# A change to a kernel

A Trainium2 kernel in Tile for eight cores. Each change is traced through the code before it is run; then its result is given, and at the end why.

## The inputs

From the reference program:

~~~python
D_MODEL = 1024
BATCH = 1
SEQ = 512
DEPTH = 2
GROUP_WIDTH = D_MODEL // 4
N_GROUP_HEADS = 4
HEAD_DIM = GROUP_WIDTH // N_GROUP_HEADS
SC_KERNEL = 3
CF_KERNEL = 31
FFN_KERNEL = 3
MOBA_BLOCK = 256
MOBA_TOPK = 3
QUERY_BLOCK = 128
ROPE_THETA = 500000.0
ROPE_DIM = HEAD_DIM // 4
MLA_Q_RANK = 3 * GROUP_WIDTH // 2
MLA_KV_RANK = GROUP_WIDTH // 2
MLA_NOPE_DIM = HEAD_DIM
MLA_ROPE_DIM = HEAD_DIM // 2
MLA_V_DIM = HEAD_DIM
D_FF = ((8 * D_MODEL // 3 + 127) // 128) * 128
EPS = 1e-6
NEG = -1e30
SC_COLS = 3 * GROUP_WIDTH
CF_COLS = 2 * GROUP_WIDTH
MOBA_COLS = 3 * GROUP_WIDTH
MLA_COLS = MLA_Q_RANK + MLA_KV_RANK + MLA_ROPE_DIM
IN_COLS = SC_COLS + CF_COLS + MOBA_COLS + MLA_COLS
SPLITS = (SC_COLS, SC_COLS + CF_COLS, SC_COLS + CF_COLS + MOBA_COLS)
MIX_WIDTH = 4 * GROUP_WIDTH
kernel_name = "hybrid_parallel_conv_moba_mla_block"
_drawn_inputs = setup_float32
def setup_float32(seed: int = 0) -> dict:
    key = jax.random.key(0)
    ks = jax.random.split(key, 20)
    f32 = jnp.float32
    def nrm(k, shape, scale):
        return jax.random.normal(k, shape, f32) * scale
    def gain(k, shape):
        return 1.0 + 0.02 * jax.random.normal(k, shape, f32)
    L = DEPTH
    return {
        "x": jax.random.normal(ks[0], (BATCH, SEQ, D_MODEL), f32),
        "norm_mix_pre": gain(ks[1], (L, D_MODEL)),
        "norm_mix_post": gain(ks[2], (L, D_MODEL)),
        "norm_ffn_pre": gain(ks[3], (L, D_MODEL)),
        "norm_ffn_post": gain(ks[4], (L, D_MODEL)),
        "w_in": nrm(ks[5], (L, D_MODEL, IN_COLS), D_MODEL ** -0.5),
        "conv_a": nrm(ks[6], (L, SC_KERNEL, GROUP_WIDTH), SC_KERNEL ** -0.5),
        "conv_b": nrm(ks[7], (L, CF_KERNEL, GROUP_WIDTH), CF_KERNEL ** -0.5),
        "conv_b_bias": nrm(ks[8], (L, GROUP_WIDTH), 0.01),
        "ln_b_gain": gain(ks[9], (L, GROUP_WIDTH)),
        "ln_b_bias": nrm(ks[10], (L, GROUP_WIDTH), 0.01),
        "mla_q_norm": gain(ks[11], (L, MLA_Q_RANK)),
        "mla_kv_norm": gain(ks[12], (L, MLA_KV_RANK)),
        "w_uq": nrm(ks[13], (L, MLA_Q_RANK, N_GROUP_HEADS * (MLA_NOPE_DIM + MLA_ROPE_DIM)), MLA_Q_RANK ** -0.5),
        "w_ukv": nrm(ks[14], (L, MLA_KV_RANK, N_GROUP_HEADS * (MLA_NOPE_DIM + MLA_V_DIM)), MLA_KV_RANK ** -0.5),
        "w_out": nrm(ks[15], (L, MIX_WIDTH, D_MODEL), MIX_WIDTH ** -0.5),
        "w_ffn_up": nrm(ks[16], (L, D_MODEL, 2 * D_FF), D_MODEL ** -0.5),
        "conv_ffn": nrm(ks[17], (L, FFN_KERNEL, 2 * D_FF), FFN_KERNEL ** -0.5),
        "w_ffn_down": nrm(ks[18], (L, D_FF, D_MODEL), D_FF ** -0.5),
    }
def setup_float32(seed=0):
    import zlib
    import numpy as np
    out = dict(_drawn_inputs(seed))
    spreads = {}
    factors = {'norm_ffn_post': 3.274,
     'conv_b_bias': 4.33,
     'ln_b_gain': 10.462,
     'ln_b_bias': 35.045,
     'mla_q_norm': 8.0,
     'mla_kv_norm': 8.0}
    for name, (base, spread) in spreads.items():
        noise = np.random.default_rng([zlib.crc32(name.encode()), seed]).standard_normal(out[name].shape)
        drawn = base * np.exp(spread * noise) if base else spread * noise
        out[name] = __import__('jax').numpy.asarray(drawn.astype(out[name].dtype))
    for name, factor in factors.items():
        out[name] = (out[name] * factor).astype(out[name].dtype)
    return out
def setup_inputs():
    return {k: jnp.asarray(v).astype(jnp.bfloat16) for k, v in setup_float32(0).items()}
~~~

## The kernel

This version passes the check below. Parts that the changes do not touch are left out, as marked.

~~~python
import numpy as np
import ml_dtypes
from concourse import bass, mybir
BF = mybir.dt.bfloat16
F32 = mybir.dt.float32
F16 = mybir.dt.float16
ALU = mybir.AluOpType
ACT = mybir.ActivationFunctionType
AX = mybir.AxisListType
G8 = [list(range(8))]
ALLX = ("core_a", "core_b", "hbm")
HEADX = ("core_a", "core_b")
D = 1024
S = 512
# ... lines 15 to 28 left out
def _tables():
# ... lines 30 to 45 left out
    own = [rows[:, s, :].reshape(-1) for s in range(2)]
# ... lines 47 to 51 left out
    for c in range(8):
# ... lines 53 to 55 left out
        qq = own[s][:128]
# ... lines 57 to 60 left out
    tm = np.concatenate([np.stack(mt), np.stack(mq2)], axis=2)
    return dict(
        tf=np.ascontiguousarray(tf).astype(np.float16),
        tm=np.ascontiguousarray(tm).astype(ml_dtypes.bfloat16),
    )
def kernel(tc, ins, outs):
    nc = tc.nc
    V, A, P, T = nc.vector, nc.scalar, nc.gpsimd, nc.tensor
    out = outs[0]
    import contextlib
    es = contextlib.ExitStack()
    with es:
        es.enter_context(tc.manual_schedule())
        cst = es.enter_context(tc.sbuf_pool(name="cst", bufs=1))
        wk = es.enter_context(tc.sbuf_pool(name="wk", bufs=1))
        rot2 = es.enter_context(tc.sbuf_pool(name="rot2", bufs=2))
        pmm = es.enter_context(tc.psum_pool(name="pmm", bufs=4))
        psm = es.enter_context(tc.psum_pool(name="psm", bufs=1))
        pac = es.enter_context(tc.psum_pool(name="pac", bufs=1))
        pwm = es.enter_context(tc.psum_pool(name="pwm", bufs=1))
        def mmt(shape=(128, 512), dt=F32, name="mm"):
            return pmm.tile(list(shape), dt, name=name, tag="mm")
        def acc2(name):
            return [
                pac.tile([128, 512], F32, name=f"{name}{h}", tag=f"ac{h}")[:, 0:256].rearrange("p (j m) -> p j m", j=4)
                for h in range(2)
            ]
        def smt(shape, dt=F32, name="sm"):
            return psm.tile(list(shape), dt, name=name, tag="sm")
        pidS = nc.sync.partition_id()
# ... lines 91 to 96 stand in the diff
        nc.sync.dma_start(out=xin[:], in_=ins["x"][0, :, :])
        stN = cst.tile([16, 128], BF, name="stN")
        nc.scalar.dma_start(out=stN[:], in_=ins["norm_mix_pre"][:, :].rearrange("l (k p) -> (l k) p", p=128))
        stQ = cst.tile([8, 128], BF, name="stQ")
        nc.scalar.dma_start(out=stQ[0:6, :], in_=ins["mla_q_norm"][:, :].rearrange("l (k p) -> (l k) p", p=128))
        nc.scalar.dma_start(out=stQ[6:8, :], in_=ins["mla_kv_norm"][:, :])
        A.preload_act_table_set("natural_log_exp_and_others")
        ident = cst.tile([128, 128], BF, name="ident")
# ... lines 105 to 110 stand in the diff
        stL = cst.tile([4, 256], BF, name="stL")
        stF = cst.tile([12, 352], BF, name="stF")
        ones = cst.tile([128, 128], BF, name="ones")
        V.memset(ones[:], 1.0)
        nJ = cst.tile([128, 128], BF, name="nJ")
        V.memset(nJ[:], -1.0 / 256)
        cen = cst.tile([128, 128], BF, name="cen")
        V.tensor_tensor(out=cen[:], in0=ident[:], in1=nJ[:], op=ALU.add)
        nid = cst.tile([128, 128], BF, name="nid")
        V.tensor_scalar(nid[:], ident[:], -1.0, None, ALU.mult)
# ... lines 121 to 124 left out
        W = []
        for l in range(L):
            w = {}
            w["T"] = cst.tile([128, 8, 3, 128], BF, name=f"wT{l}")
# ... lines 129 to 134 left out
            W.append(w)
        hS = pidS // 2
        def gate(dst, src):
            P.tensor_copy(dst, src)
        def load_m(l):
# ... lines 140 to 162 stand in the diff
            w = W[l]
            V.tensor_copy(w["M"][:, :, 544:560], w["M"][:, :, 528:544])
            V.tensor_copy(w["M"][:, :, 560:576], w["M"][:, :, 512:528])
        def rot_uq(l):
            w = W[l]
            V.tensor_copy(w["UQ"][:, :, 96:112], w["UQ"][:, :, 80:96])
            V.tensor_copy(w["UQ"][:, :, 112:128], w["UQ"][:, :, 64:80])
        def load_out(l):
            w = W[l]
            wo = ins["w_out"][l, :, :]
# ... lines 173 to 177 left out
        def load_up(l):
            w = W[l]
            wu = ins["w_ffn_up"][l, :, :].rearrange("(k p) n -> p k n", p=128)
            nc.sync.dma_start(out=w["U"][:, :, 0:352], in_=wu[:, :, bass.ds(pidS * 352, 352)])
            nc.sync.dma_start(out=w["U"][:, :, 352:704], in_=wu[:, :, bass.ds(pidS * 352 + 2816, 352)])
        def load_down(l):
            w = W[l]
            wd = ins["w_ffn_down"][l, :, :]
            nc.sync.dma_start(out=w["D"][:, 0:2, :], in_=wd[0:256, :].rearrange("(t p) n -> p t n", p=128))
            nc.sync.dma_start(out=w["D"][0:96, 2, :], in_=wd[256:352, :])
        tabf = cst.tile([128, 1920], F16, name="tabf")
        tabm = cst.tile([128, 320], BF, name="tabm")
        def load_tabf():
            nc.sync.dma_start(out=tabf[64:128, :], in_=dr["tf"][bass.ds(pidS, 1), :, :].rearrange("a p f -> (a p) f"))
        kt = tabf[:, 0:1088]
        cq = tabf[:, 1088:1600]
        mq = tabf[:, 1600:1856]
        mr = tabf[:, 1856:1920]
# ... lines 196 to 208 stand in the diff
            T.transpose(out=xtp[:, k, :], in_=xin[:, 128 * k : 128 * k + 128], identity=ident[0:64, 0:64])
        colsN = cst.tile([128, 16], F32, name="colsN")
        tp = smt([128, 16], BF, name="tpn")
        T.transpose(out=tp[:], in_=stN[:], identity=ident[0:16, 0:16])
        V.tensor_copy(colsN[:], tp[:])
        colsQ = cst.tile([128, 8], F32, name="colsQ")
        identh = cst.tile([128, 128], F16, name="identh")
        colsB = cst.tile([128, 48], F32, name="colsB")
        def gcol(n, l):
            t, o = (colsN, 8 * l) if n == 0 else (colsB, 16 * (n - 1) + 8 * l)
            return t[:, o : o + 8].unsqueeze(2).to_broadcast([128, 8, 64])
        xs = rot2.tile([128, 8, 64], BF, name="xs", tag="xs")
# ... lines 221 to 234 stand in the diff
        colsL = cst.tile([128, 2, 4], F32, name="colsL")
        def prep_colsA():
            tp = smt([128, 8], BF, name="tpq")
            T.transpose(out=tp[:], in_=stQ[:], identity=ident[0:8, 0:8])
            V.tensor_copy(colsQ[:], tp[:])
            tp = smt([64, 70], BF, name="tpa")
            T.transpose(out=tp[:], in_=stA[:], identity=ident[0:70, 0:70])
# ... lines 242 to 247 left out
            V.tensor_copy(identh[:], ident[:])
        def prep_late():
            stL2 = cst.tile([4, 2, 128], BF, name="stL2")
            V.tensor_copy(stL2[:].rearrange("q b (r p) -> q b r p", r=8), stL[:].rearrange("q (r b p) -> q b r p", r=8, b=2))
            tp = smt([128, 2, 4], BF, name="tpl")
            for b in range(2):
                T.transpose(out=tp[:, b, :], in_=stL2[:, b, :], identity=ident[0:4, 0:4])
            V.tensor_copy(colsL[:], tp[:])
            tf = smt([128, 3, 12], BF, name="tpf")
            for t in range(3):
                kt_ = 128 if t < 2 else 96
                T.transpose(out=tf[0:kt_, t, :], in_=stF[:, 128 * t : 128 * t + kt_], identity=ident[0:12, 0:12])
# ... lines 260 to 262 left out
            T.transpose(out=tp[:], in_=stB[:], identity=ident[0:48, 0:48])
            V.tensor_copy(colsB[:], tp[:])
        Dg = []
        for l in range(L):
            Dg.append(dict(
                ff=cst.tile([128, 9, 128], BF, name=f"dff{l}"),
                ca=cst.tile([32, 3, 32], BF, name=f"dca{l}"),
# ... lines 270 to 274 left out
                E.tensor_scalar(Dg[l]["ca"][:, tap, :], ident[0:32, 0:32], colsA[0:32, 3 * l + tap : 1 + 3 * l + tap], None, ALU.mult)
            for m in range(8):
                E.tensor_scalar(Dg[l]["cb"][:, m, :], id4[:], colsC[:, l, m : m + 1], None, ALU.mult)
        def prep_ff(l, lo, hi, E):
            for i in range(lo, hi):
                half, t = divmod(i, 3)
# ... lines 281 to 288 left out
        vpad = cst.tile([32, 514], F16, name="vpad")
# ... lines 290 to 294 left out
        Vm = cst.tile([128, 4, 128], BF, name="Vm")
        VM = cst.tile([128, 4, 128], BF, name="VM")
# ... lines 297 to 306 left out
        def warm(n, cols=128):
            for _ in range(n):
                T.matmul(out=wsc[:, 0:cols], lhsT=ident[:], rhs=ones[:, 0:cols], start=True, stop=True)
# ... lines 310 to 318 left out
        class RstdX:
            def __init__(s, x):
                s.x = x
                s.sq = rot2.tile([128, 8, 64], BF, name="sq", tag="sq")
            def square(s, h):
                hs = slice(4 * h, 4 * h + 4)
                A.activation(out=s.sq[:, hs, :], in_=s.x[:, hs, :], func=ACT.Square)
            def sum(s):
                s.ps = smt([128, 64])
                colsum(s.sq, range(8), s.ps[:], 8)
            def keep(s):
                s.v = wk.tile([128, 64], F32, name="ssq")
                V.tensor_copy(s.v[:], s.ps[:])
            def rstd(s):
                r = rot2.tile([128, 64], F32, name="r", tag="r")
                rstd_of(r[:], s.ps[:], 1024)
                return r
        def post(x, yps, n, l, nxt):
# ... lines 337 to 341 left out
            if nxt is not None:
                xa = wk.tile([128, 8, 64], F32, name="xa", tag="xgm0" if nxt[0] else "xgf0")
                V.tensor_tensor(out=xa[:], in0=x[:], in1=gcol(*nxt), op=ALU.mult)
            for h in range(2):
                A.activation(out=sq[:, H[h], :], in_=yps[h], func=ACT.Square)
                V.tensor_tensor(out=yg[:, H[h], :], in0=yps[h], in1=gcol(n, l)[:, H[h], :], op=ALU.mult)
            warm(5)
            colsum(sq, range(0, 4), ps[:], 8)
            warm(3)
# ... lines 351 to 354 left out
            xs = rot2.tile([128, 8, 64], F16 if nxt == (0, 1) else BF, name="xs", tag="xs")
# ... lines 356 to 358 left out
            for h in range(2):
                if nxt is not None:
                    V.tensor_tensor(out=yn[:, H[h], :], in0=yg[:, H[h], :], in1=gcol(*nxt)[:, H[h], :], op=ALU.mult)
            for h in range(2):
                V.tensor_tensor(out=yn[:, H[h], :], in0=yn[:, H[h], :], in1=bc(r[:])[:, H[h], :], op=ALU.mult)
                V.tensor_tensor(out=xs[:, H[h], :], in0=xa[:, H[h], :], in1=yn[:, H[h], :], op=ALU.add)
            if nxt is not None:
                for h in range(2):
# ... lines 367 to 375 stand in the diff
                        xg[h][:], xs[:, 4 * h : 4 * h + 4, :].rearrange("p k m -> p (k m)"),
                        remote_sem=cc.sems[h], repeat="R p f -> S p R f")
                r = rfn()
                inc2 = cc.remote_dma_broadcast_einops(rg[:], r[:], remote_sem=cc.sems[2], repeat="R p f -> S p R f")
                for h in range(2):
                    cc.wait_inc(cc.sems[h], inc, acquire=[xg[h][:]])
                cc.wait_inc(cc.sems[2], inc2, acquire=[rg[:]])
            return xg, rg, r
        def xk(xg, k):
            return xg[k // 4][:, :, 64 * (k % 4) : 64 * (k % 4) + 64]
        offs = [0, 256, 448, 576]
        class Attn:
            def __init__(s, qT, kT, Vt, scale, Y2, ob, rc):
                s.qT, s.kT, s.Vt, s.scale, s.Y2, s.ob = qT, kT, Vt, scale, Y2, ob
                s.diag = wk.tile([128, 2, 128], BF, name=f"diag{ob}")
                s.pT = wk.tile([128, 640], BF, name=f"pT{ob}")
                s.rc = rc
            def smax(s, t):
                N = 256 * (t + 1)
                sp = mmt(name="sp")
                T.matmul(out=sp[:, 0:N], lhsT=s.qT[:, 128 * t : 128 * t + 128], rhs=s.kT[:, 0:N], start=True, stop=False)
                T.matmul(out=sp[:, N - 256 : N], lhsT=ident[:], rhs=mskS, start=False, stop=True)
                m = rot2.tile([128, 1], F32, name="mx", tag="mx")
                V.reduce_max(out=m[:], in_=sp[:, 0:N], axis=AX.X)
                A.activation(out=s.diag[:, t, :], in_=nid[:], func=ACT.Copy, scale=m[:])
            def probs(s, gi):
                g = ((0, 1), (2, 3))[gi]
                st = mmt(name="st")
                g0 = offs[g[0]]
                for kb in g:
# ... lines 406 to 415 stand in the diff
                s.ov = mmt((128, 256), name="ov")
                for kb in range(4):
                    q0 = 64 * kb
                    T.matmul(out=s.ov[:, q0:256], lhsT=s.Vt[:, kb, :], rhs=s.pT[:, offs[kb] : offs[kb] + 256 - q0],
                             start=(kb == 0), stop=(kb == 3))
            def norm(s):
                ob, db = s.ob, 64 - s.ob
                rc = s.rc[ob : ob + 64, :]
                A.activation(out=rc, in_=s.ov[db : db + 64, :], func=ACT.Ln)
                A.activation(out=rc, in_=rc, func=ACT.Exp, scale=-1.0)
# ... lines 426 to 436 stand in the diff
            Ep = {}
            def proj(t, ks):
                if t not in Ep:
                    Ep[t] = mmt()
                for k in ks:
                    T.matmul(out=Ep[t][:].rearrange("p (r m) -> p r m", r=8), lhsT=w["T"][:, k, t, :], rhs=xk(xg, k), start=(k == 0), stop=(k == 7))
            def evict(t):
                e = wk.tile([128, 512], F16, name=f"E{t}")
                V.tensor_tensor(out=e[:], in0=Ep[t][:], in1=rgf, op=ALU.mult)
# ... lines 446 to 453 left out
            def zsum():
                for k in range(3):
                    T.matmul(out=zps[:, 0, :], lhsT=ones[:], rhs=csq[:, k, :], start=(k == 0), stop=(k == 2))
                T.matmul(out=zps[:, 1, :], lhsT=ones[:], rhs=csq[:, 3, :], start=True, stop=True)
# ... lines 458 to 460 left out
            kr = wk.tile([128, 64], F16, name="kr")
            def zgain():
                V.tensor_tensor(out=k1[64:96, :], in0=zm[64:96, 4, :], in1=mr[64:96, :], op=ALU.mult)
                V.tensor_tensor(out=k2[64:96, :], in0=zm[96:128, 4, :], in1=mr[96:128, :], op=ALU.mult)
                V.tensor_tensor(out=zg[:, 0:3, :], in0=zm[:, 0:3, :], in1=colsQ[:, 3 * l : 3 * l + 3].unsqueeze(2).to_broadcast([128, 3, 64]), op=ALU.mult)
                V.tensor_scalar(zg[:, 3, :], zm[:, 3, :], colsQ[:, 6 + l : 7 + l], None, ALU.mult)
            lnq = wk.tile([128, 2, 64], F32, name="lnq")
            rq = wk.tile([128, 2, 64], F32, name="rq")
# ... lines 469 to 479 stand in the diff
                    hs = slice(4 * h, 4 * h + 4)
                    V.tensor_tensor(out=h16[:, hs, :], in0=xgf[:, hs, :], in1=bc(r[:])[:, hs, :], op=ALU.mult)
                rot_in(0)
                prep_colsA()
                prep_conv(0, V)
                warm(10)
                own_down(h16)
                A.activation(out=csq[:], in_=zm[:, 0:4, :], func=ACT.Square)
                warm(6)
# ... lines 489 to 491 left out
                A.activation(out=lnq[:, 0, :], in_=zps[:, 0, :], func=ACT.Ln, scale=1.0 / 384, bias=epsc[:])
                A.activation(out=lnq[:, 1, :], in_=zps[:, 1, :], func=ACT.Ln, scale=1.0 / 128, bias=epsc[:])
            else:
                def rfn():
                    rs.square(0)
                    own_down(xs)
                    A.activation(out=csq[:], in_=zm[:, 0:4, :], func=ACT.Square)
                    rs.square(1)
                    warm(6)
                    zsum()
                    warm(2)
                    rs.sum()
                    zgain()
                    rs.keep()
                    return rs.rstd()
                xg, rg, r = gather_x(xs, rfn, "m", F16)
                rgf = rg[:].rearrange("p r m -> p (r m)")
                proj(1, range(8))
                ms = wk.tile([128, 2, 64], F32, name="ms")
                for i, n in enumerate((384, 128)):
                    V.scalar_tensor_tensor(out=ms[:, i, :], in0=rs.v[:], scalar=n * EPS / 1024, in1=zps[:, i, :], op0=ALU.mult, op1=ALU.add)
                    A.activation(out=lnq[:, i, :], in_=ms[:, i, :], func=ACT.Ln, scale=1.0 / n, bias=eps2[:])
                V.tensor_tensor(out=k1[64:96, :], in0=k1[64:96, :], in1=k2[64:96, :], op=ALU.add)
                V.tensor_tensor(out=kr[64:96, :], in0=k1[64:96, :], in1=r[64:96, :], op=ALU.mult)
            A.activation(out=rq[:], in_=lnq[:], func=ACT.Exp, scale=-0.5)
            m1 = wk.tile([128, 4, 64], F16, name="m1")
# ... lines 518 to 524 left out
            kg = wk.tile([128, 512], F16, name="kg")
            with tc.collective(replica_groups=G8, shared_outs=[mg[:], mkv[:], kg[64:96, :]], sems=1) as cc:
                i1 = cc.remote_dma_broadcast_einops(kg[64:96, :], kr[64:96, :], remote_sem=cc.sems[0], repeat="R p m -> S p (R m)")
                i1 += cc.remote_dma_broadcast_einops(mkv[:], m1[:, 3, :], remote_sem=cc.sems[0], repeat="R p m -> S p (R m)")
                i1 += cc.remote_dma_broadcast_einops(mg[:], m1[:, 0:3, :].rearrange("p k m -> p (k m)"), remote_sem=cc.sems[0], repeat="R p f -> S p R f")
                cc.wait_inc(cc.sems[0], i1, acquire=[mg[:], mkv[:], kg[64:96, :]])
            if l == 0:
                prep_pads()
                rot_uq(0)
                gate(w["O"][0:1, 0, 0:1], mkv[0:1, 0:1])
                load_out(0)
            E2 = evict(1)
            th = wk.tile([128, 512], F32, name="th", tag="yg")
            gl = wk.tile([64, 512], F16, name="gl")
            V.tensor_scalar(gl[32:64, :], E2[32:64, :], -40.0, None, ALU.max)
            A.activation(out=th[32:64, :], in_=gl[32:64, :], func=ACT.Exp, scale=-1.0)
            A.activation(out=th[32:64, :], in_=th[32:64, :], func=ACT.Ln, bias=1.0)
            A.activation(out=th[32:64, :], in_=th[32:64, :], func=ACT.Exp, scale=-1.0)
            E1 = evict(0)
            rk = mmt(name="rk")
            T.matmul(out=rk[64:128, :], lhsT=kt[64:128, 1024:1088], rhs=E2[64:128, :], start=True, stop=True)
            proj(2, range(8))
            rq_ = mmt(name="rqp")
            T.matmul(out=rq_[64:128, :], lhsT=kt[64:128, 1024:1088], rhs=E1[64:128, :], start=True, stop=True)
            t2 = wk.tile([128, 512], BF, name="t2", tag="t2")
            kT = wk.tile([128, 512], F16, name="kT", tag="kT")
            V.tensor_tensor(out=kT[64:128, :], in0=E2[64:128, :], in1=kt[64:128, 0:512], op=ALU.mult)
            V.tensor_tensor(out=t2[64:128, :], in0=rk[64:128, :], in1=kt[64:128, 512:1024], op=ALU.mult)
            V.tensor_tensor(out=kT[64:128, :], in0=kT[64:128, :], in1=t2[64:128, :], op=ALU.add)
            V.tensor_tensor(out=ush[0:32, 30:542], in0=E1[32:64, :], in1=th[32:64, :], op=ALU.mult)
            for j in range(1, 4):
                if j == 3:
                    V.tensor_copy(ush[32 * j : 32 * j + 32, 30 - j : 542 - j], ush[0:32, 30:542])
                else:
                    A.copy(out=ush[32 * j : 32 * j + 32, 30 - j : 542 - j], in_=ush[0:32, 30:542])
            q2 = wk.tile([128, 256], BF, name="q2")
            qT = wk.tile([128, 256], F16, name="qT")
            V.tensor_tensor(out=own256(qT[64:128, :]), in0=own(E1[64:128, :]), in1=own256(cq[64:128, 0:256]), op=ALU.mult)
            V.tensor_tensor(out=own256(q2[64:128, :]), in0=own(rq_[64:128, :]), in1=own256(cq[64:128, 256:512]), op=ALU.mult)
            V.tensor_tensor(out=qT[64:128, :], in0=qT[64:128, :], in1=q2[64:128, :], op=ALU.add)
            E3 = evict(2)
            qp = mmt(name="qp")
            for j in range(3):
                T.matmul(out=qp[:].rearrange("p (r m) -> p r m", r=8), lhsT=w["UQ"][:, j, :], rhs=mg[:, :, 64 * j : 64 * j + 64], start=(j == 0), stop=(j == 2))
            kp = mmt(name="kp")
            T.matmul(out=kp[0:64, :], lhsT=w["UKV"][:, 0:64], rhs=mkv[:], start=True, stop=True)
            A.copy(out=kg[0:64, :], in_=kp[0:64, :])
# ... lines 572 to 584 stand in the diff
            Y1b = wk.tile([64, 512], F16, name="Y1b")
            A.activation(out=Y1b[32:64, :], in_=cp2[32:64, :], func=ACT.Identity, bias=colsA[32:64, 68 + l : 69 + l])
            y1b = wk.tile([128, 2, 64], F16, name="y1b")
            with tc.collective(replica_groups=G8, shared_outs=[y1b[:]], sems=1) as cc:
                i1 = cc.remote_dma_broadcast_einops(y1b[:], Y1b[32:64, :], remote_sem=cc.sems[0], rearrange="R (a p) (S m) -> S (R p) a m", sizes=dict(a=2))
# ... lines 590 to 634 stand in the diff
            rstd_of(rl[:], lps, 256)
            xz = wk.tile([128, 2, 64], F32, name="xz")
            tl = wk.tile([128, 2, 64], F32, name="tl")
            for a in range(2):
                V.scalar_tensor_tensor(out=xz[:, a, :], in0=xc[:, a, :], scalar=colsL[:, a, l : l + 1], in1=rl[:], op0=ALU.mult, op1=ALU.mult)
# ... lines 640 to 642 left out
            ma.norm()
            A.activation(out=tl[:], in_=tl[:], func=ACT.Exp, scale=-1.0)
            ml.norm()
            y2g = wk.tile([128, 8, 32], F16, name="y2g")
            with tc.collective(replica_groups=G8, shared_outs=[y2g[:]], sems=1) as cc:
                i1 = cc.remote_dma_broadcast_einops(y2g[:], Y2[:], remote_sem=cc.sems[0], rearrange="R p (S i) -> S p R i")
                cc.wait_inc(cc.sems[0], i1, acquire=[y2g[:]])
            A.activation(out=tl[:], in_=tl[:], func=ACT.Ln, bias=1.0)
            A.activation(out=tl[:], in_=tl[:], func=ACT.Exp, scale=-1.0)
            yb = wk.tile([128, 2, 64], F16, name="yb")
            V.tensor_tensor(out=yb[:], in0=xz[:], in1=tl[:], op=ALU.mult)
            yps = acc2("yps")
            def wo(kk, j, rhs):
                T.matmul(out=yps[j // 4][:, j % 4, :], lhsT=w["O"][:, kk, 128 * j : 128 * j + 128], rhs=rhs,
                         start=(kk == 0 and j % 4 == 0), stop=(kk == 7), skip_group_check=True)
            for kk in range(2):
                for j in range(8):
                    wo(kk, j, y1g[:, kk, :])
            warm(16)
# ... lines 662 to 668 left out
        def ffn(x, xs, l):
            w = W[l]
            rs = RstdX(x)
            order = [3, 0, 4, 1, 5, 2]
            ups = {}
            def up_mm(i, ks):
                half, t = divmod(i, 3)
                kt_ = 128 if t < 2 else 96
                if i not in ups:
                    ups[i] = mmt()
                c0 = 352 * half + 128 * t
                for k in ks:
# ... lines 681 to 698 stand in the diff
            act = wk.tile([128, 3, 512], BF, name="act")
            tgs = {}
# ... lines 701 to 707 stand in the diff
                kt_ = 128 if t < 2 else 96
                if half == 0:
                    cp = mmt(name="cps")
                    for tap in range(3):
                        T.matmul(out=cp[0:kt_, :], lhsT=Dg[l]["ff"][0:kt_, 3 * i + tap, 0:kt_], rhs=U[i][0:kt_, tap : tap + 512], start=(tap == 0), stop=(tap == 2))
                    tgs[t] = rot2.tile([128, 512], F16, name="tg", tag="tg")
                    A.activation(out=tgs[t][0:kt_, :], in_=cp[0:kt_, :], func=ACT.Silu)
                    V.tensor_tensor(out=act[0:kt_, t, :], in0=tgs[t][0:kt_, :], in1=cvs[t][0:kt_, :], op=ALU.mult)
                else:
                    cv = rot2.tile([128, 512], F16, name="cv", tag="cv")
                    col = lambda tap: colsF[0:kt_, t, 6 + 3 * l + tap : 7 + 3 * l + tap]
                    V.tensor_scalar(cv[0:kt_, :], U[i][0:kt_, 0:512], col(0), None, ALU.mult)
                    for tap in (1, 2):
                        V.scalar_tensor_tensor(out=cv[0:kt_, :], in0=U[i][0:kt_, tap : tap + 512], scalar=col(tap), in1=cv[0:kt_, :], op0=ALU.mult, op1=ALU.add)
                    cvs[t] = cv
            up(order[0])
            for n in range(1, 6):
                up(order[n])
                conv(order[n - 1])
                if l == 0 and n < 4:
                    prep_ff(1, n - 1, n, A)
            PJ = [[0, 1], [2, 3], [4, 5], [6], [7]]
            pg = [wk.tile([128, 8, len(p), 64], BF, name=f"pg{i}") for i, p in enumerate(PJ)]
            PT = [wk.tile([128, len(p), 512], BF, name=f"PT{i}", tag=f"PT{i % 2}" if i < 3 else ("kT" if i == 3 else "t2")) for i, p in enumerate(PJ)]
            fps = acc2("fps")
            dps = {}
            def down(j, ts):
                if j not in dps:
                    dps[j] = mmt(name="dp")
                for t in ts:
                    kt_ = 128 if t < 2 else 96
                    T.matmul(out=dps[j][:], lhsT=w["D"][0:kt_, t, 128 * j : 128 * j + 128], rhs=act[0:kt_, t, :], start=(t == 0), stop=(t == 2))
            down(0, (0, 1))
            conv(order[5])
# ... lines 742 to 747 stand in the diff
            incs = []
# ... lines 749 to 755 stand in the diff
                            A.copy(out=PT[i][:, jj, :], in_=dps[j][:])
                    incs.append(cc.remote_dma_broadcast_einops(pg[i][:], PT[i][:], remote_sem=cc.sems[i], rearrange="R p j (S m) -> S p R j m"))
                for i in range(len(PJ)):
# ... lines 759 to 770 stand in the diff
        ops = [pac.tile([64, 512], BF, name=f"op{h}", tag=f"ac{h}") for h in range(2)]
        orow = wk.tile([64, 1024], BF, name="orow", tag="xrow")
        for k in range(8):
            T.transpose(out=ops[k // 4][:, 128 * (k % 4) : 128 * (k % 4) + 128], in_=xs[:, k, :], identity=ident[:])
        V.tensor_copy(orow[:, 0:512], ops[0][:])
        A.copy(out=orow[:, 512:1024], in_=ops[1][:])
        ogs = [wk.tile([64, 8, 256], BF, name=f"og{i}", tag=f"xg{'mf'[i // 2]}{i % 2}") for i in range(4)]
        with tc.collective(replica_groups=G8, shared_outs=[o[:] for o in ogs], sems=4) as cc:
            for i in range(4):
                i1 = cc.remote_dma_broadcast_einops(ogs[i][:], orow[:, 256 * i : 256 * i + 256], remote_sem=cc.sems[i], repeat="R p f -> S p R f")
            for i in range(4):
                cc.wait_inc(cc.sems[i], i1, acquire=[ogs[i][:]])
        for i in range(4):
            nc.sync.dma_start(out=out[0, :, 256 * i : 256 * i + 256].rearrange("(r p) c -> p r c", p=64), in_=ogs[i][:])
~~~

## The check

Each version is built for the chip and then run in the instruction-level simulator with its race detector on. The run must end, and the outputs must be finite and agree with the reference within bounds. A version can fail by a data race, a semaphore race, a deadlock, NaN or inf, wrong values, a read of memory that it has not written, or a refusal by the build. The simulator fills memory that was never written with NaN and refuses most reads of bytes that still belong to an earlier tile. Tile gives a tile its slot at its first write; tiles of one tag take their slots in the order in which the code first writes them, while other ready work may be reordered; a deadlock over slots is found when the kernel is built. The race detector takes semaphore waits and drains, with what follows from them, as order. Queue order serves between TensorE's matmuls and transposes, except in the row-tile case below; on another engine it does not order a compute instruction's write after an earlier compute instruction's read, whatever the distance. It also counts as data races, when nothing orders them, two engines on one PSUM bank and 32-partition quadrant, reads included; two matmuls from different row tiles of one tiling mode into one bank and quadrant; and two Pool instructions in which different Q7 cores both read or both write the same 16 partitions, the cores being counted from each operand's start partition. A wait on an engine's compute instruction covers its earlier compute instructions. Most reads of SBUF or PSUM bytes last written under another tensor's name are refused, padding included.

## Change 1, to the kernel above

~~~diff
--- before.py
+++ after.py
@@ -91,6 +91,7 @@
         pidG = nc.gpsimd.partition_id()
         pidV = nc.vector.partition_id()
         parV = pidV % 2
+        parA = nc.scalar.partition_id() % 2
         tb = _tables()
         dr = {k: nc.inline_tensor(v, name="tab_" + k) for k, v in tb.items()}
         xin = wk.tile([64, 1024], BF, name="xin", tag="xrow")
@@ -105,6 +106,10 @@
         P.memset(ident[:], 0.0)
         P.affine_select(out=ident[:], in_=ident[:], compare_op=ALU.not_equal, fill=1.0, base=0,
                         pattern=[[-1, 128]], channel_multiplier=1)
+        xg0 = [wk.tile([128, 8, 256], BF, name=f"xgm{h}", tag=f"xgm{h}") for h in range(2)]
+        rg0 = wk.tile([128, 8, 64], F32, name="rgm", tag="rgm")
+        es0 = contextlib.ExitStack()
+        cc0 = es0.enter_context(tc.collective(replica_groups=G8, shared_outs=[xg0[0][:], xg0[1][:], rg0[:]], sems=3))
         stA = cst.tile([70, 64], BF, name="stA")
         V.memset(stA[:], 0.0)
         stB = cst.tile([48, 128], BF, name="stB")
@@ -140,23 +145,20 @@
             w = W[l]
             wi = ins["w_in"][l, :, :].rearrange("(k p) n -> p k n", p=128)
             nc.sync.dma_start(out=w["M"][:, :, 0:544], in_=wi[:, :, 2048:2592])
-        def load_in(l):
-            w = W[l]
+        def load_t(l, t):
             wi = ins["w_in"][l, :, :].rearrange("(k p) n -> p k n", p=128)
-            if l:
-                load_m(l)
-            else:
-                gate(w["T"][0:1, 0, 1, 0:1], xs[0:1, 0, 0:1])
             sp = [
-                (1, 0, 32, 512, 32), (1, 32, 32, 1024, 32), (1, 64, 64, 1536, 64),
-                (0, 0, 32, 0, 32), (0, 32, 32, 768, 32), (0, 64, 64, 1280, 64),
-                (2, 0, 64, 1792, 64), (2, 64, 32, 256, 32),
+                [(0, 32, 0, 32), (32, 32, 768, 32), (64, 64, 1280, 64)],
+                [(0, 32, 512, 32), (32, 32, 1024, 32), (64, 64, 1536, 64)],
+                [(0, 64, 1792, 64), (64, 32, 256, 32)],
             ]
-            for t, c0, n, off, st in sp:
+            for c0, n, off, st in sp[t]:
                 nc.sync.dma_start(
-                    out=w["T"][:, :, t, c0 : c0 + n],
+                    out=W[l]["T"][:, :, t, c0 : c0 + n],
                     in_=wi[:, :, bass.ds((pidS if st == 32 else hS) * st + off, n)],
                 )
+        def load_u(l):
+            w = W[l]
             nc.sync.dma_start(out=w["UQ"][:, :, 0:96], in_=ins["w_uq"][l, :, :].rearrange("(k p) n -> p k n", p=128))
             nc.sync.dma_start(out=w["UKV"][:], in_=ins["w_ukv"][l, :, :])
         def rot_in(l):
@@ -196,13 +198,6 @@
         mskT = tabm[:, 0:64]
         mskS = tabm[:, 64:320]
         load_m(0)
-        load_tabf()
-        nc.gpsimd.dma_start(out=stA[6:68, 0:32], in_=ins["conv_b"][:, :, :].rearrange("l t c -> (l t) c"))
-        nc.gpsimd.dma_start(out=stA[0:6, 0:32], in_=ins["conv_a"][:, :, :].rearrange("l t c -> (l t) c"))
-        nc.gpsimd.dma_start(out=stA[68:70, 32:64], in_=ins["conv_b_bias"][:, :])
-        for n, nm in enumerate(["norm_mix_post", "norm_ffn_pre", "norm_ffn_post"]):
-            nc.gpsimd.dma_start(out=stB[16 * n : 16 * n + 16, :],
-                                in_=ins[nm][:, :].rearrange("l (k p) -> (l k) p", p=128))
         x = rot2.tile([128, 8, 64], F32, name="x", tag="x")
         xtp = pac.tile([128, 8, 64], BF, name="xtp", tag="ac0")
         for k in range(8):
@@ -221,14 +216,19 @@
         for h in range(2):
             hs = slice(4 * h, 4 * h + 4)
             V.tensor_tensor(out=xs[:, hs, :], in0=xtp[:, hs, :], in1=gcol(0, 0)[:, hs, :], op=ALU.mult)
+            inc0 = cc0.remote_dma_broadcast_einops(
+                xg0[h][:], xs[:, hs, :].rearrange("p k m -> p (k m)"), remote_sem=cc0.sems[h], repeat="R p f -> S p R f")
+        gate(W[0]["T"][0:1, 0, 1, 0:1], xs[0:1, 0, 0:1])
+        load_t(0, 1)
+        load_t(0, 0)
+        load_tabf()
+        nc.gpsimd.dma_start(out=stA[6:68, 0:32], in_=ins["conv_b"][:, :, :].rearrange("l t c -> (l t) c"))
+        nc.gpsimd.dma_start(out=stA[0:6, 0:32], in_=ins["conv_a"][:, :, :].rearrange("l t c -> (l t) c"))
+        nc.gpsimd.dma_start(out=stA[68:70, 32:64], in_=ins["conv_b_bias"][:, :])
+        for n, nm in enumerate(["norm_mix_post", "norm_ffn_pre", "norm_ffn_post"]):
+            nc.gpsimd.dma_start(out=stB[16 * n : 16 * n + 16, :],
+                                in_=ins[nm][:, :].rearrange("l (k p) -> (l k) p", p=128))
         V.tensor_copy(x[:], xtp[:])
-        load_in(0)
-        nc.sync.dma_start(out=tabm[:], in_=dr["tm"][bass.ds(pidS, 1), :, :].rearrange("a p f -> (a p) f"))
-        cf = ins["conv_ffn"][:, :, :].rearrange("l t n -> (l t) n")
-        for half in range(2):
-            nc.sync.dma_start(out=stF[6 * half : 6 * half + 6, :], in_=cf[:, bass.ds(pidS * 352 + 2816 * half, 352)])
-        nc.sync.dma_start(out=stL[0:2, :], in_=ins["ln_b_gain"][:, :])
-        nc.sync.dma_start(out=stL[2:4, :], in_=ins["ln_b_bias"][:, :])
         colsA = cst.tile([64, 70], F32, name="colsA")
         colsC = cst.tile([128, 2, 8], F32, name="colsC")
         colsF = cst.tile([128, 3, 12], F32, name="colsF")
@@ -367,9 +367,9 @@
                     V.tensor_tensor(out=yg[:, H[h], :], in0=yg[:, H[h], :], in1=bc(r[:])[:, H[h], :], op=ALU.mult)
                     V.tensor_tensor(out=xn[:, H[h], :], in0=x[:, H[h], :], in1=yg[:, H[h], :], op=ALU.add)
             return xn, xs
-        def gather_x(xs, rfn, nm, dt=BF):
-            xg = [wk.tile([128, 8, 256], dt, name=f"xg{nm}{h}", tag=f"xg{nm}{h}") for h in range(2)]
-            rg = wk.tile([128, 8, 64], F32, name=f"rg{nm}")
+        def gather_x(xs, rfn, nm, dt=BF, xg=None):
+            xg = xg or [wk.tile([128, 8, 256], dt, name=f"xg{nm}{h}", tag=f"xg{nm}{h}") for h in range(2)]
+            rg = wk.tile([128, 8, 64], F32, name=f"rg{nm}", tag=f"rg{nm}")
             with tc.collective(replica_groups=G8, shared_outs=[xg[0][:], xg[1][:], rg[:]], sems=3) as cc:
                 for h in range(2):
                     inc = cc.remote_dma_broadcast_einops(
@@ -406,10 +406,14 @@
                     q0 = 64 * kb
                     o0 = offs[kb] - g0
                     n = 256 - q0
-                    T.matmul(out=st[:, o0 : o0 + n], lhsT=s.kT[:, 128 * kb : 128 * kb + 128], rhs=s.qT[:, q0:256], start=True, stop=False)
-                    T.matmul(out=st[:, o0 : o0 + 64], lhsT=ident[:], rhs=mskT, start=False, stop=False)
-                    dd = s.diag[:].rearrange("p a b -> p (a b)")
-                    T.matmul(out=st[:, o0 : o0 + n], lhsT=ones[:], rhs=dd[:, q0:256], start=False, stop=True)
+                    T.matmul(out=st[:, o0 : o0 + n], lhsT=s.kT[:, 128 * kb : 128 * kb + 128], rhs=s.qT[:, q0:256], start=(kb == g[0]), stop=False, skip_group_check=True)
+                    T.matmul(out=st[:, o0 : o0 + 64], lhsT=ident[:], rhs=mskT, start=False, stop=False, skip_group_check=True)
+                dd = s.diag[:].rearrange("p a b -> p (a b)")
+                for kb in g:
+                    q0 = 64 * kb
+                    o0 = offs[kb] - g0
+                    n = 256 - q0
+                    T.matmul(out=st[:, o0 : o0 + n], lhsT=ones[:], rhs=dd[:, q0:256], start=False, stop=True, skip_group_check=True)
                 n = sum(256 - 64 * kb for kb in g)
                 A.activation(out=s.pT[:, g0 : g0 + n], in_=st[:, 0:n], func=ACT.Exp, scale=float(s.scale))
             def pv(s):
@@ -426,11 +430,13 @@
                 V.tensor_tensor(out=s.Y2[ob : ob + 64, :], in0=s.ov[ob : ob + 64, :], in1=rc, op=ALU.mult)
         def own(ap):
             return ap.rearrange("p (s h i) -> p s h i", s=8, h=2)[:, :, bass.ds(parV, 1), :]
+        def ownA(ap):
+            return ap.rearrange("p (s h i) -> p s h i", s=8, h=2)[:, :, bass.ds(parA, 1), :]
         def own256(ap):
             return ap.rearrange("p (s o i) -> p s o i", s=8, o=1)
         def mixer(x, xs, l):
             w = W[l]
-            rs = RstdX(x)
+            rs = RstdX(x) if l else None
             zm = pac.tile([128, 512], F32, name="zm", tag="ac0")[:, 0:320].rearrange("p (j m) -> p j m", j=5)
             csq = wk.tile([128, 4, 64], BF, name="csq")
             zps = mmt((128, 2, 64), name="zps")
@@ -469,11 +475,7 @@
             if l == 0:
                 xgf = wk.tile([128, 8, 64], F32, name="xgf", tag="yg")
                 V.tensor_tensor(out=xgf[:], in0=x[:], in1=gcol(0, l), op=ALU.mult)
-                rs.square(0)
-                rs.square(1)
-                warm(34)
-                rs.sum()
-                xg, rg, r = gather_x(xs, rs.rstd, "m")
+                xg, rg, r = xg0, rg0, r0
                 rgf = rg[:].rearrange("p r m -> p (r m)")
                 h16 = wk.tile([128, 8, 64], F16, name="h16")
                 for h in range(2):
@@ -572,13 +574,24 @@
             QM = wk.tile([96, 256], F16, name="QM")
             u1 = wk.tile([128, 256], F32, name="u1")
             u2 = wk.tile([128, 256], F32, name="u2")
-            V.tensor_copy(own256(QM[0:64, :]), own(qp[0:64, :]))
+            A.copy(out=own256(QM[0:64, :]), in_=ownA(qp[0:64, :]))
             V.tensor_tensor(out=own256(u1[64:96, :]), in0=own(qp[64:96, :]), in1=own256(mq[64:96, :]), op=ALU.mult)
             V.tensor_tensor(out=own256(u2[64:96, :]), in0=own(qp[96:128, :]), in1=own256(mq[96:128, :]), op=ALU.mult)
             V.tensor_tensor(out=QM[64:96, :], in0=u1[64:96, :], in1=u2[64:96, :], op=ALU.add)
             vp2 = mmt((128, 4, 64), name="vp2")
             for kb in range(4):
                 T.matmul(out=vp2[:, kb, :], lhsT=mkv[:, 128 * kb : 128 * kb + 128], rhs=w["UKV"][:, 64:128], start=True, stop=True)
+            vp = mmt((128, 4, 64), F16, name="vp")
+            for kb in range(4):
+                T.transpose(out=vp[:, kb, :], in_=E3[0:64, 128 * kb : 128 * kb + 128], identity=identh[0:64, 0:64])
+            A.copy(out=VM[:, :, 64:128], in_=vp2[:])
+            A.copy(out=Vm[:, :, 0:64], in_=vp[:])
+            Y2 = wk.tile([128, 256], F16, name="Y2")
+            rc = wk.tile([128, 256], F32, name="rc")
+            ma = Attn(qT[64:128, :], kT[64:128, :], Vm, 64 ** -0.5, Y2, 0, rc)
+            ml = Attn(QM[0:96, :], kg[0:96, :], VM, 96 ** -0.5, Y2, 64, rc)
+            ma.smax(0)
+            ma.smax(1)
             cp2 = mmt(name="cp2")
             for m in range(8):
                 T.matmul(out=cp2[32:64, :], lhsT=Dg[l]["cb"][:, m, :], rhs=ush[:, 4 * m : 4 * m + 512], start=(m == 0), stop=(m == 7))
@@ -590,45 +603,34 @@
                 cc.wait_inc(cc.sems[0], i1, acquire=[y1b[:]])
             gate(w["U"][0:1, 0, 0:1], Y1b[32:33, 0:1])
             load_up(l)
-            vp = mmt((128, 4, 64), F16, name="vp")
-            for kb in range(4):
-                T.transpose(out=vp[:, kb, :], in_=E3[0:64, 128 * kb : 128 * kb + 128], identity=identh[0:64, 0:64])
-            A.copy(out=VM[:, :, 64:128], in_=vp2[:])
-            A.copy(out=Vm[:, :, 0:64], in_=vp[:])
-            Y2 = wk.tile([128, 256], F16, name="Y2")
-            rc = wk.tile([128, 256], F32, name="rc")
-            ma = Attn(qT[64:128, :], kT[64:128, :], Vm, 64 ** -0.5, Y2, 0, rc)
-            ml = Attn(QM[0:96, :], kg[0:96, :], VM, 96 ** -0.5, Y2, 64, rc)
-            ma.smax(0)
-            ma.smax(1)
-            V.tensor_tensor(out=vpad[:, 2:514], in0=E1[0:32, :], in1=E2[0:32, :], op=ALU.mult)
             ml.smax(0)
             ml.smax(1)
             if l == 0:
                 prep_late()
-            Y1 = wk.tile([32, 512], F16, name="Y1")
-            cp = mmt(name="cp")
-            for tap in range(3):
-                T.matmul(out=cp[64:96, :], lhsT=Dg[l]["ca"][:, tap, :], rhs=vpad[:, tap : tap + 512], start=(tap == 0), stop=(tap == 2))
-            V.tensor_tensor(out=Y1[0:32, :], in0=cp[64:96, :], in1=E3[64:96, :], op=ALU.mult)
-            ma.probs(0)
-            ma.probs(1)
-            ml.probs(0)
-            ml.probs(1)
-            y1g = wk.tile([128, 2, 64], F16, name="y1g")
-            with tc.collective(replica_groups=G8, shared_outs=[y1g[:]], sems=1) as cc:
-                i1 = cc.remote_dma_broadcast_einops(y1g[:], Y1[:], remote_sem=cc.sems[0], rearrange="R (a p) (S m) -> S (R p) a m", sizes=dict(a=2))
-                cc.wait_inc(cc.sems[0], i1, acquire=[y1g[:]])
             xcp = smt([128, 3, 64], name="xcp")
             xc = xcp[:, 0:2, :]
             lps = xcp[:, 2, :]
             for a in range(2):
                 for b in range(2):
                     T.matmul(out=xc[:, a, :], lhsT=(cen if a == b else nJ)[:], rhs=y1b[:, b, :], start=(b == 0), stop=(b == 1))
+            ma.probs(0)
+            ma.probs(1)
             xq = wk.tile([128, 2, 64], BF, name="xq")
             A.activation(out=xq[:], in_=xc, func=ACT.Square)
             for a in range(2):
                 T.matmul(out=lps, lhsT=ones[:], rhs=xq[:, a, :], start=(a == 0), stop=(a == 1))
+            V.tensor_tensor(out=vpad[:, 2:514], in0=E1[0:32, :], in1=E2[0:32, :], op=ALU.mult)
+            Y1 = wk.tile([32, 512], F16, name="Y1")
+            ml.probs(0)
+            cp = mmt(name="cp")
+            for tap in range(3):
+                T.matmul(out=cp[64:96, :], lhsT=Dg[l]["ca"][:, tap, :], rhs=vpad[:, tap : tap + 512], start=(tap == 0), stop=(tap == 2))
+            V.tensor_tensor(out=Y1[0:32, :], in0=cp[64:96, :], in1=E3[64:96, :], op=ALU.mult)
+            ml.probs(1)
+            y1g = wk.tile([128, 2, 64], F16, name="y1g")
+            with tc.collective(replica_groups=G8, shared_outs=[y1g[:]], sems=1) as cc:
+                i1 = cc.remote_dma_broadcast_einops(y1g[:], Y1[:], remote_sem=cc.sems[0], rearrange="R (a p) (S m) -> S (R p) a m", sizes=dict(a=2))
+                cc.wait_inc(cc.sems[0], i1, acquire=[y1g[:]])
             ma.pv()
             ml.pv()
             rl = wk.tile([128, 64], F32, name="rl")
@@ -681,18 +683,24 @@
                     T.matmul(out=ups[i][0:kt_, :].rearrange("p (r m) -> p r m", r=8), lhsT=w["U"][:, k, c0 : c0 + kt_], rhs=xk(xg, k), start=(k == 0), stop=(k == 7))
             rs.square(0)
             rs.square(1)
-            warm(20)
-            rs.sum()
+            warm(24)
             def rfn():
+                up_mm(order[0], range(0, 4))
+                rs.sum()
+                up_mm(order[0], range(4, 8))
                 r = rs.rstd()
                 A.preload_act_table_set("silu_and_others")
                 return r
-            xg, rg, r = gather_x(xs, rfn, "f")
+            xg = [wk.tile([128, 8, 256], BF, name=f"xgf{h}", tag=f"xgf{h}") for h in range(2)]
+            xg, rg, r = gather_x(xs, rfn, "f", xg=xg)
             rgf = rg[:].rearrange("p r m -> p (r m)")
             gate(w["D"][0:1, 0, 0:1], xg[0][0:1, 0, 0:1])
             load_down(l)
             if l == 0:
-                load_in(1)
+                load_m(1)
+                for t in (1, 0, 2):
+                    load_t(1, t)
+                load_u(1)
                 load_out(1)
                 prep_conv(1, V)
                 prep_ff(0, 0, 3, A)
@@ -701,7 +709,8 @@
             cvs = {}
             def up(i):
                 kt_ = 128 if i % 3 < 2 else 96
-                up_mm(i, range(8))
+                if i != order[0]:
+                    up_mm(i, range(8))
                 V.tensor_tensor(out=U[i][0:kt_, 2:514], in0=ups[i][0:kt_, :], in1=rgf[0:kt_, :], op=ALU.mult)
             def conv(i):
                 half, t = divmod(i, 3)
@@ -742,6 +751,7 @@
             A.preload_act_table_set("natural_log_exp_and_others")
             down(1, (0, 1))
             down(2, (0, 1))
+            down(3, (0, 1))
             if l == 0:
                 rot_in(1)
                 rot_uq(1)
@@ -749,7 +759,7 @@
             with tc.collective(replica_groups=G8, shared_outs=[p[:] for p in pg], sems=len(PJ)) as cc:
                 for i, p in enumerate(PJ):
                     for jj, j in enumerate(p):
-                        down(j, (2,) if j < 3 else (0, 1, 2))
+                        down(j, (2,) if j < 4 else (0, 1, 2))
                         if j % 2:
                             V.tensor_copy(PT[i][:, jj, :], dps[j][:])
                         else:
@@ -759,12 +769,32 @@
                     cc.wait_inc(cc.sems[i], incs[i], acquire=[pg[i][:]])
             for i, p in enumerate(PJ):
                 h, o = divmod(p[0], 4)
-                if i >= 2:
+                if i in (2, 3):
                     warm(5)
                 for R in range(8):
                     T.matmul(out=fps[h][:, o : o + len(p), :], lhsT=ident[:], rhs=pg[i][:, R, :, :],
                              start=(o == 0 and R == 0), stop=(R == 7), skip_group_check=True)
             return post(x, fps, 3, l, (0, 1) if l == 0 else None)
+        rs0 = RstdX(x)
+        rs0.square(0)
+        rs0.square(1)
+        warm(34)
+        rs0.sum()
+        r0 = rs0.rstd()
+        inc1 = cc0.remote_dma_broadcast_einops(rg0[:], r0[:], remote_sem=cc0.sems[2], repeat="R p f -> S p R f")
+        gate(W[0]["T"][0:1, 0, 2, 0:1], r0[0:1, 0:1])
+        load_t(0, 2)
+        load_u(0)
+        nc.sync.dma_start(out=tabm[:], in_=dr["tm"][bass.ds(pidS, 1), :, :].rearrange("a p f -> (a p) f"))
+        cf = ins["conv_ffn"][:, :, :].rearrange("l t n -> (l t) n")
+        for half in range(2):
+            nc.sync.dma_start(out=stF[6 * half : 6 * half + 6, :], in_=cf[:, bass.ds(pidS * 352 + 2816 * half, 352)])
+        nc.sync.dma_start(out=stL[0:2, :], in_=ins["ln_b_gain"][:, :])
+        nc.sync.dma_start(out=stL[2:4, :], in_=ins["ln_b_bias"][:, :])
+        for h in range(2):
+            cc0.wait_inc(cc0.sems[h], inc0, acquire=[xg0[h][:]])
+        cc0.wait_inc(cc0.sems[2], inc1, acquire=[rg0[:]])
+        es0.close()
         for l in range(L):
             x, xs = mixer(x, xs, l)
             x, xs = ffn(x, xs, l)
~~~

### Trace

1. Hunks in order.
   - `parA` is a new ScalarE register.
   - `xg0` takes tags xgm0/xgm1, `rg0` takes tag rgm, and `cc0` opens early with 3 semaphores.
   - `load_in` becomes `load_t` and `load_u`.
   - `load_tabf` and the stA/stB loads move down. Two `cc0` broadcasts of `xs` halves are added.
   - tabm, stF and stL loads move to the end of `kernel`.
   - `gather_x` takes an optional `xg`, and rg gets an explicit tag.
   - `probs` has one start per bank, with the diag matmuls in a second loop.
   - `ownA` is new. The layer-0 mixer uses `xg0, rg0, r0`.
   - The QM copy moves to ScalarE. vp, Vm, VM, `ma` and its smax move before cp2. xcp, vpad, Y1 and probs are reordered.
   - In `ffn`, `rfn` now holds two `up_mm` calls, `xg` is made before `gather_x`, and `up` skips the matmuls for `order[0]`.
   - `down(3, (0, 1))` moves early. The warm condition changes.
   - `rs0`, `r0`, the rg0 broadcast and the `cc0` waits come before the layer loop.

2. Is the weight loading still complete? `sp[t]` gives, for t=0, columns 0-31, 32-63, 64-127; for t=1 the same; for t=2, 0-63 and 64-95. The eight pieces match the removed list by offset and width. `load_t(0, 1)`, `load_t(0, 0)`, `load_t(0, 2)` and `load_u(0)` all precede `mixer`. For layer 1, `load_m(1)`, three `load_t` calls and `load_u(1)` replace `load_in(1)`. Closed.

3. Are the moved tables written before use? tabm, stF and stL are loaded in the last block, which runs before `mixer` although `mixer` is defined earlier. `mskS` is first read in `smax` and stL in `prep_late`, both inside the loop. stA is loaded before `prep_colsA`. Closed.

4. The early collective: `cc0` sends xg0[0] on sems[0], xg0[1] on sems[1] and rg0 on sems[2]. Each wait names its own semaphore and acquires the matching tile. `inc0` is the value of the second half's call and serves both halves; the calls have equal shapes (512 source elements per partition), and `gather_x` uses `inc` alike. `proj` reads xg0 only in `mixer`, after `es0.close()`. No other collective opens while `cc0` is open. Closed.

5. Is `r0` known to `mixer`? It is a closure name set before the first call. `rs0.square` reads x, written by `V.tensor_copy(x[:], xtp[:])` earlier, and `rs0.sum` writes an sm tile that `rstd` drains. `rs` is None for layer 0, and the printed uses `rs.square`, `rs.sum` and `rs.v` stand in the else branch. Closed for the printed lines.

6. `probs` on one bank. gi=0: kb=0 covers columns 0-255 and kb=1 columns 256-447. kb=0 starts, clearing the bank's bits in all four quadrants, and sets columns 0-255. kb=1 has start False; its columns still have clear bits, so it overwrites. The mask adds to 64 columns of each block, and the diag loop adds to columns whose bits are set. gi=1: 128 columns, then 64; the same. The old form restarted at kb=1 after block 0 was finished; the new form accumulates block 0 after block 1's first write, and only one start keeps that legal. The Trainium skill's PSUM page gives this as one of two idioms for groups sharing a bank. Closed.

7. The ScalarE QM copy reads `qp` partitions 0-63 in PSUM and writes SBUF f16; both are legal for that engine. `parA` is that engine's own register. Two engines read qp's bank (`V.tensor_tensor` on 64-127, ScalarE on 0-63), but the quadrants differ. Closed.

8. mm slots in the mixer, four buffers. After qp and kp come vp2, vp, sp, sp, cp2, sp, sp, st and so on. vp2 and vp are drained by the two `A.copy` lines before the first sp; each sp is drained by `reduce_max`, cp2 by the Y1b activation. `xcp` holds the sole sm slot, but `prep_late` comes before it and no printed sm tile is made until its readers. Closed.

9. mm slots in `ffn`. dps 0, 1, 2 and 3 fill four slots after the last conv's tile is drained. In the loop, `down(0, (2,))` finishes dps[0], it is copied out, and only `down(4, ...)` asks for a fifth slot. `j < 4` pairs with `down(3, (0, 1))`. Closed.

10. Who fills `xg` before the matmuls in `rfn`? `up_mm(order[0], range(0, 4))` reads `xk(xg, k)`. With order[0]=3, c0=352 and kt_=128, k=0..3 reads xg[0][:, :, 0:64] through [:, :, 192:256], and the second call reads xg[1]. These bytes come only from the eight cores' remote broadcasts.

11. Where is `rfn` called? In `gather_x`: two broadcasts on `cc.sems[h]`; then `r = rfn()`; then the rg broadcast; then `cc.wait_inc(cc.sems[h], inc, acquire=[xg[h][:]])` for h=0,1. So all eight matmuls are traced before either wait. In the passing form `up(order[0])` ran its `up_mm` after `gather_x` had returned, behind both waits. The mixer's `rfn` for layer 1 reads xs, x and zm-side tiles, never xg.

12. Could something else hold the matmuls? First candidate: the dependency tracker, if it counts the broadcast's destination as a local write. That covers this core's own send at most; the other seven slices (r in `[:, r, :]`) are written by other cores, and their arrival is known here only through `cc.sems[h]`. Second candidate: TensorE queue order. The matmuls stand ahead of the waits, so a later acquire cannot order an earlier read after the data. Third: `rs.sum()` and the r chain come after the first four matmuls and involve no remote arrival. Fourth: the lhsT dependency on w["U"] orders only the local load. None closes the question.

13. The consequence. Core c's TensorE reads xg[0] slices 0..7 while cores 0..7 write those bytes by remote DMA, with no semaphore between write and read. Nor is the reverse order given: the collective was opened before the reads, so a peer's permission to write does not depend on them. This is an unordered read and write of the same SBUF bytes, on every schedule.

14. How else could it show? In layer 0 the xgf0 and xgf1 tags have no earlier printed writer: `xa` takes "xgm0" when `nxt[0]` is nonzero, and the mixer's `post` call is left out. If the matmul runs ahead of the data, it meets never-written bytes, NaN by the simulator's fill. In layer 1, xgf0 last held `xa` from the layer-0 ffn `post`, whose nxt is (0, 1), so an early read could meet another tile's bytes. Both depend on timing; the missing order does not.

15. Weighing. Steps 2 to 9 close. The fault is in `ffn`'s `rfn`: up-projection matmuls on `xg` before the `wait_inc` that acquires it. The unordered pair is certain, and a read of unwritten memory is the next likely face of the same fault. The forecast is a data race on xg between incoming remote writes and TensorE reads, in layer 0's ffn.

Verdict before the run: it fails with a data race (chance of passing: 7 in 100).

### Result

The version failed with a data race.

~~~text
concourse.bass_interp.WorkerRaceCondition: Worker process crashed during simulation: 2 (exit code 1), 4 (exit code 1), 5 (exit code 1), 7 (exit code 1)
Worker 2 raised bass_rust.RaceCondition: Multi-core race on xgf0_835: prior op issued by core 1, current op issued by core 1 (detected on core 1)
READ(xgf0_835) without proper synchronization with prior op WRITE(xgf0_835) that updates collective_7_88 to 2, but this READ only waited on collective_7_88 >= 0.
Prior Instruction I-840 :  PL RemoteDMABroadcastHostgenTriggerAnt wait:S[monotonic_255]>=R[Pool_monotonic_255_cnt] out=[dt.bfloat16@xgf0_835_set:[[2048, 128], [1, 2048]]] in=[dt.bfloat16@xs_796_set:[[512, 128], [1, 256]]] contiguous_bytes=512 remote_sem=108 remote_sem_name=collective_7_88 local_sem_update=SyncUpdate(sync_type='semaphore', id=132, ant_name='DMAHOSTGEN3_88', update_mode='sem-add-imm', update_value=16, update_reg=None) src_stride_d=0 src_stride_i=262144 src_stride_j=0 dst_stride_s=512 dst_stride_i=262144 dst_stride_j=0 dim_i=128 dim_j=1 dst_shared=False cce=0 cce_dtype=0 replica_ [cut]
Current Instruction I-843 :  PE Matmult wait:S[DMAHOSTGEN3_88]>=64 out=[dt.float32@mm_842_set:[[512, 128], [1, 512]]] in=[dt.bfloat16@xgf0_835_set:[[2048, 128], [256, 8], [1, 64]], dt.bfloat16@wU0_166_set+352:[[5632, 128], [1, 128]]] start_tensor_calc=True stop_tensor_calc=False tile_size=(128, 128) tile_position=(0, 0) ldweights=False  layer=timed_kernel
Prior Instruction Traceback:
File "kernel.py", line 800, in kernel
x, xs = ffn(x, xs, l)
File "kernel.py", line 695, in ffn
xg, rg, r = gather_x(xs, rfn, "f", xg=xg)
File "kernel.py", line 375, in gather_x
inc = cc.remote_dma_broadcast_einops(
~~~

## Trying a fix

Steps 10 to 13 found it: the PE read of xgf0_835 (I-843) waited on collective_7_88 >= 0, while the broadcast write I-840 raises it to 2. Declaring both xg waits before `rfn()` supplies the full count and keeps the early matmuls before the rg exchange.

~~~diff
--- before.py
+++ after.py
@@ -376,8 +376,8 @@
                         xg[h][:], xs[:, 4 * h : 4 * h + 4, :].rearrange("p k m -> p (k m)"),
                         remote_sem=cc.sems[h], repeat="R p f -> S p R f")
+                for h in range(2):
+                    cc.wait_inc(cc.sems[h], inc, acquire=[xg[h][:]])
                 r = rfn()
                 inc2 = cc.remote_dma_broadcast_einops(rg[:], r[:], remote_sem=cc.sems[2], repeat="R p f -> S p R f")
-                for h in range(2):
-                    cc.wait_inc(cc.sems[h], inc, acquire=[xg[h][:]])
                 cc.wait_inc(cc.sems[2], inc2, acquire=[rg[:]])
             return xg, rg, r
~~~

Both halves are then acquired before `up_mm` reads them, and `wait_inc` itself holds no engine. The new risk is a circular wait, since rg now follows matmuls that need every peer's xg; each core issues those two sends first, so no cycle closes. The layer-1 mixer's `rfn` reads no xg. A later fault in `ffn` or layer 1, hidden by the early stop, remains the main doubt. Chance of passing: 87 in 100.

The patched version passed the check.

The pass confirms that the two earlier declarations close the race and that the new order forms no deadlock; the patched version was not run on a chip. The patch cures the fault and keeps every part of the change. It gives up some independence: `rs.sum()` follows the first four matmuls on TensorE, so the rg send now waits for the peers' xg[0]. Calling `rs.sum()` before them would avoid that.

## Why change 1 failed

The deciding rule is a tool fact: `cc.wait_inc` executes nothing by default, and of the accesses to its `acquire=` buffers only later ones wait. Before the change, the reads followed both declarations.

On a chip this does harm: the matmul would not wait for the peers' slices and could multiply stale bytes (not run). The DMA page of the Trainium skill treats data as landed only once the full completion count has arrived.

The trace in hindsight. The forecast was right, by the real cause. Steps 10 to 13 decided it: step 11 sets `rfn()` before both waits, and step 12 rules out other order.

Step 4 is wrong in "512 source elements per partition". Each half of `xs` has 4 × 64 = 256 elements, which is 512 bytes in bf16. Its conclusion, equal shapes, holds.

The result answers step 12's first doubt: the read had a wait on the send's local semaphore, yet that gave no order on the remote count.

Step 14's unwritten or stale bytes were not seen in a run and rest partly on the left-out mixer `post` call. Step 5 also leans on left-out lines. No second fault showed: the patched version passed.

To carry over. When work moves into a callback that runs between a collective's sends and its `cc.wait_inc`, check every buffer the callback reads: one listed only in a later `acquire=` gets no order from that wait, so something else must order the read.
